# A change to a kernel

A Trainium2 kernel in Tile. Each change is traced through the code before it is run; then its result is given, and at the end why.

## The inputs

From the reference program:

~~~python
D_MODEL = 1024
BATCH = 1
SEQ = 256
DEPTH = 2
CHUNK = 64
Q_BLOCK = 128
NORM_EPS = 1e-6
POOL_WIDTH = D_MODEL // 4
POOL_GROUPS = 4
POOL_GROUP_DIM = POOL_WIDTH // POOL_GROUPS
POOL_WINDOWS = (2, 4, 8, 16)
CONV_WIDTH = D_MODEL // 4
CONV_K = 3
SGU_WIDTH = D_MODEL // 4
SGU_GROUPS = 4
SGU_GROUP_DIM = SGU_WIDTH // SGU_GROUPS
SGU_SEG = 128
DIFF_HEADS = 4
DIFF_QK_DIM = 64
DIFF_V_DIM = 2 * DIFF_QK_DIM
ATTN_WIDTH = DIFF_HEADS * DIFF_V_DIM
REL_BUCKETS = 32
REL_MAX_DIST = 128
N_SOFTMAX_MAPS = 2 * DIFF_HEADS
N_BRANCH = 4
D_FF = 2816
N_EXPERTS = 8
TOP_K = 2
D_FF_EXPERT = 3584
N_DENSE = (DEPTH + 1) // 2
N_MOE = DEPTH // 2
OFF_POOL = 0
OFF_CONV = OFF_POOL + POOL_WIDTH
OFF_SGU = OFF_CONV + 3 * CONV_WIDTH
OFF_ATTN = OFF_SGU + 2 * SGU_WIDTH
OFF_GATE = OFF_ATTN + 3 * ATTN_WIDTH
IN_COLS = OFF_GATE + N_BRANCH * D_MODEL
kernel_name = "hybrid_pool_conv_sgu_diffattn_moe"
~~~

The reference program's inputs, by name, type and shape:

~~~text
x: float32 [1, 256, 1024]
rel_bias: float32 [32, 8]
norm1_g: float32 [2, 1024]
w_in: float32 [2, 1024, 7168]
pool_w: float32 [2, 4, 64, 64]
pool_scale: float32 [2, 256]
conv_w: float32 [2, 3, 256]
sgu_ln_g: float32 [2, 256]
sgu_w: float32 [2, 4, 128, 128]
sgu_b: float32 [2, 4, 128]
q_norm_g: float32 [2, 64]
k_norm_g: float32 [2, 64]
diff_lambda: float32 [2, 4, 64]
subln_g: float32 [2, 128]
w_branch_pool: float32 [2, 256, 1024]
w_branch_conv: float32 [2, 256, 1024]
w_branch_sgu: float32 [2, 256, 1024]
w_branch_attn: float32 [2, 512, 1024]
w_out: float32 [2, 1024, 1024]
norm2_g: float32 [2, 1024]
ffn_w_gate_up: float32 [1, 1024, 5632]
ffn_w_down: float32 [1, 2816, 1024]
router_w: float32 [1, 1024, 8]
moe_w_gate_up: float32 [1, 8, 1024, 7168]
moe_w_down: float32 [1, 8, 3584, 1024]
~~~

## The kernel

This version passes the check below. Parts that the changes do not touch are left out, as marked.

~~~python
import math
from contextlib import ExitStack
import numpy as np
import concourse.bass as bass
import concourse.tile as tile
from concourse import mybir
from concourse._compat import with_exitstack
F32 = mybir.dt.float32
F32R = mybir.dt.float32r
I32 = mybir.dt.int32
U32 = mybir.dt.uint32
AF = mybir.ActivationFunctionType
OP = mybir.AluOpType
AX = mybir.AxisListType
S = 256
D = 1024
KT = 8
HEADS = 4
OFF_POOL, OFF_CONV, OFF_SGU, OFF_ATTN, OFF_GATE = 0, 256, 1024, 1536, 3072
IN_COLS = 7168
D_FF = 2816
FE = 3584
# ... lines 23 to 29 stand in the diff
RAW_MORE = 3
AHEAD = 4
HL_BUFS = 6
@with_exitstack
def trunk(ctx: ExitStack, tc: tile.TileContext, x, rel_bias, norm1_g, w_in, pool_w, pool_scale,
          conv_w, sgu_ln_g, sgu_w, sgu_b, q_norm_g, k_norm_g, diff_lambda, subln_g,
          w_branch_pool, w_branch_conv, w_branch_sgu, w_branch_attn, w_out, norm2_g,
          ffn_w_gate_up, ffn_w_down, router_w, moe_w_gate_up, moe_w_down,
          c_bucket, c_count, out):
    nc = tc.nc
    mm = nc.tensor.matmul
    V = nc.vector
    A = nc.scalar
    const = ctx.enter_context(tc.tile_pool(name="const", bufs=1))
    rawp = ctx.enter_context(tc.tile_pool(name="raw", bufs=RAW_BUFS))
    hlp = ctx.enter_context(tc.tile_pool(name="hl", bufs=HL_BUFS))
    psm = ctx.enter_context(tc.tile_pool(name="psm", bufs=4, space=bass.MemoryType.PSUM))
    dram = ctx.enter_context(tc.tile_pool(name="scratch", bufs=1, space=bass.MemoryType.DRAM))
    ctx.enter_context(tc.manual_schedule())
    def cols(w, c0):
        return (w[:, c0:c0 + 256].rearrange("(k p) c -> p k c", p=128), (8, 256))
    def rows(w, r0):
        return (w[r0:r0 + 256, :].rearrange("(k p) c -> p k c", p=128), (2, 1024))
    def wide(w, half, c0):
        return (w[half * 512:half * 512 + 512, c0:c0 + 512].rearrange("(k p) c -> p k c", p=128), (4, 512))
    blocks = []
    for l in range(2):
        def gates(b):
            return [cols(w_in[l], OFF_GATE + b * D + 256 * i) for i in range(4)]
        def projection(w):
            return [rows(w[l], 256 * i) for i in range(w.shape[1] // 256)]
        def branch(b, w):
            g = gates(b)
            return g[:1] + projection(w) + g[1:]
        blocks += [cols(w_in[l], OFF_ATTN + 256 * i) for i in range(5)]
        blocks += [cols(w_in[l], OFF_POOL), cols(w_in[l], OFF_ATTN + 256 * 5)]
        blocks += [cols(w_in[l], OFF_CONV + 256 * i) for i in range(3)]
        blocks += branch(0, w_branch_pool)
        blocks += [cols(w_in[l], OFF_SGU + 256), cols(w_in[l], OFF_SGU)]
        blocks += branch(1, w_branch_conv) + branch(2, w_branch_sgu) + branch(3, w_branch_attn)
        blocks += projection(w_out)
        if l == 0:
            n = D_FF // 256
            for j in range(n + 1):
                if j < n:
                    blocks += [cols(ffn_w_gate_up[0], 256 * j), cols(ffn_w_gate_up[0], D_FF + 256 * j)]
                if j:
                    blocks += [rows(ffn_w_down[0], 256 * (j - 1))]
    GE = FE // 512
# ... lines 79 to 85 stand in the diff
    def expert_blocks(paired=frozenset()):
        for i in range(NG + 1):
            if i < NG:
                e, j = divmod(i, GE)
                for c0 in (512 * j, FE + 512 * j):
                    blocks.extend(later(wide, moe_w_gate_up, e, half, c0) for half in range(2))
                if e in paired:
                    plain.add(2 * len(blocks) - 3)
            if i:
                e, j = divmod(i - 1, GE)
                if i == NG:
                    blocks.extend(later(wide, moe_w_down, e, j, c0) for c0 in (0, 512))
                else:
                    blocks.extend(later(rows, moe_w_down, e, 512 * j + r0) for r0 in (0, 256))
    dense_blocks = len(blocks)
    more = {}
    expert_blocks(PAIRED)
    pos = {"prep": 0, "use": 0}
    ready = {}
    raw = {}
    fetched = set()
    def fetch(u):
        i, half = divmod(u, 2)
        if u in fetched:
            return
        src, (a, c) = blocks[i]
        if callable(src):
            src = src()
        hs = slice(half * a // 2, (half + 1) * a // 2)
        if half == 0:
            n = (i - dense_blocks) % (RAW_BUFS + RAW_MORE)
            pool = more["p"] if i >= dense_blocks and n >= RAW_BUFS else rawp
            raw[i] = pool.tile([128, a, c], F32, tag="raw", name="raw")
        if i < 2 or i >= len(blocks) - 4:
            fetched.add(u)
            nc.sync.dma_start(raw[i][:, hs], src[:, hs])
        else:
            fetched.update((u, u + 1))
            nc.sync.dma_start(raw[i], src)
    def prep(u, later=None):
        fetch(u)
        i, half = divmod(u, 2)
        a, c = blocks[i][1]
        t = raw[i][:, half * a // 2:(half + 1) * a // 2]
        if u in plain:
            ready[u] = (t, None)
            return
        h = hlp.tile([128, a // 2, c], F32R, tag="h", name="wh")
        lo = hlp.tile([128, a // 2, c], F32R, tag="l", name="wl")
        A.copy(h, t)
        ready[u] = (h, lo)
        def low(E=V):
            E.tensor_sub(lo, t, h.bitcast(F32))
        if later is None:
            low()
        else:
            later.append(low)
    def prep_to(u, later=None):
        while pos["prep"] <= u:
            prep(pos["prep"], later)
            pos["prep"] += 1
    def nxt():
        u = pos["use"]
        pos["use"] += 1
        prep_to(min(u + AHEAD, 2 * len(blocks) - 1))
        return ready.pop(u)
    def mm3(o, lh, ll, rh, rl, start, stop):
        mm(o, lh, rh, start=start, stop=False, skip_group_check=True)
        mm(o, lh, rl, start=False, stop=False, skip_group_check=True)
        mm(o, ll, rh, start=False, stop=stop, skip_group_check=True)
    loaded = {"set": None}
    TANH_SETS = ("exp_and_others", "gelu_and_others", "silu_and_others")
    def act_set(*names):
        if loaded["set"] not in names:
            A.preload_act_table_set(names[0])
            loaded["set"] = names[0]
    LN_EXP = "natural_log_exp_and_others"
    psa = {}
    def bank(tag="mm"):
        return (psm if tag == "mm" else psa["p"]).tile([128, 512], F32, tag=tag, name=tag)
# ... lines 166 to 181 left out
    V.tensor_scalar(ident, jp, 0.0, None, op0=OP.is_equal)
# ... lines 183 to 186 left out
    g2c = cv[:, 24:32]
    dense = ExitStack()
    dw = dense.enter_context(tc.tile_pool(name="dense", bufs=1))
    psa["p"] = dense.enter_context(tc.tile_pool(name="psa", bufs=4, space=bass.MemoryType.PSUM))
# ... lines 191 to 196 left out
    oneh = dw.tile([32, 384], F32, tag="at", name="oneh")
# ... lines 198 to 210 left out
    def rsqrt(name, ss, n, r2=None, first=G, pool=dw):
# ... lines 212 to 216 left out
        first.tensor_scalar(v, ss, 1.0 / n, EPS, op0=OP.mult, op1=OP.add)
        V.tensor_scalar(r.bitcast(I32), v.bitcast(I32), -0.5, float(0x5F3759DF), op0=OP.mult, op1=OP.add)
# ... lines 219 to 227 left out
    def norm_in(b, g):
        for k in (2 * b, 2 * b + 1):
            A.activation(xh[:, k], hT[:, k], AF.Copy, scale=g[:, k:k + 1])
            V.scalar_tensor_tensor(xl[:, k], hT[:, k], g[:, k:k + 1], xh[:, k].bitcast(F32),
                                   op0=OP.mult, op1=OP.subtract)
    def norm_sq(src=None):
        for b in range(4):
            sqs[b] = work(b)
            A.activation(sqs[b], v2(src[b]) if src else hT[:, 2 * b:2 * b + 2], AF.Square)
# ... lines 237 to 240 left out
    def norm_a():
        ps = bank()
# ... lines 243 to 245 left out
        nr["tok"] = rsqrt("n", ps[:, 0:2], D, first=V)
    def norm_b():
        ps = bank()
# ... lines 249 to 251 left out
    def cm_block(ps, mid=None):
        for half in range(2):
# ... lines 254 to 256 left out
            for kk in range(4):
                k = half * 4 + kk
                for n in range(2):
                    c = slice(n * 128, n * 128 + 128)
                    mm3(ps[:, n * S:n * S + S], h[:, kk, c], lo[:, kk, c], xh[:, k], xl[:, k],
                        k == 0 and n == 0, k == KT - 1)
    def tm_block(ps, mid=None):
        for half in range(2):
            first = pos["use"] == 0
# ... lines 266 to 268 left out
            if first:
                ki = [(kk, i, slice(i * 128, i * 128 + 128)) for kk in range(4) for i in range(2)]
                for kk, i, t in ki:
                    mm(ps[:, i * S:i * S + S], xh[:, kk, t], h[:, kk], start=kk == 0 and i == 0, stop=False,
                       skip_group_check=True)
                    mm(ps[:, i * S:i * S + S], xl[:, kk, t], h[:, kk], start=False, stop=False,
                       skip_group_check=True)
                for kk, i, t in ki:
                    mm(ps[:, i * S:i * S + S], xh[:, kk, t], lo[:, kk], start=False, stop=False,
                       skip_group_check=True)
                continue
            for kk in range(4):
                k = half * 4 + kk
                for i in range(2):
                    t = slice(i * 128, i * 128 + 128)
                    mm3(ps[:, i * S:i * S + S], xh[:, k, t], xl[:, k, t], h[:, kk], lo[:, kk],
                        k == 0 and i == 0, k == KT - 1)
    def row_block(accs, yh, yl, k0, first, last, hook=None):
        def part(b, k, w):
            for n in range(2):
                c = slice((2 * b + n) * 128, (2 * b + n + 1) * 128)
                mm3(accs[b][:, n * S:n * S + S], w[0][:, 0, c], w[1][:, 0, c], yh[:, k0 + k], yl[:, k0 + k],
                    first and n == 0 and k == 0, last and k == 1)
# ... lines 292 to 299 left out
        ps = xin[b] = bank("ac")
# ... lines 301 to 304 left out
    def x_split(b):
        src = v2(xin[b])
        for n in range(2):
            A.activation(xh[:, 2 * b + n], src[:, n], AF.Copy, scale=cv[:, 2 * b + n:2 * b + n + 1])
        for n in range(2):
            k = 2 * b + n
            V.scalar_tensor_tensor(xl[:, k], src[:, n], cv[:, k:k + 1], xh[:, k].bitcast(F32),
# ... lines 312 to 316 left out
        ps = bank()
# ... lines 318 to 320 left out
    ps = bank()
# ... lines 322 to 332 left out
    def back(t):
        (part, (step, n)) = t.ap
        return bass.AP(tensor=t.tensor, offset=t.offset + (n - 1) * step, ap=[part, [-step, n]])
    bias = dw.tile([128, 8, 256], F32, name="bias")
    ps = bank()
# ... lines 338 to 345 left out
    def place_bias():
        nc.gpsimd.dma_start(bias, bass.AP(tensor=relb.tensor, offset=relb.offset + 1,
# ... lines 348 to 351 left out
        ps = bank()
        nc.tensor.transpose(ps[:, 0:128], vrow, ident)
        V.tensor_copy(cv[:, 16:128], ps[:, 16:128])
    def token_mix(l, done):
# ... lines 356 to 360 left out
        def loads():
            dl = dw.tile([128, 4, 64], F32, tag="g1", name="dl")
            nc.gpsimd.dma_start(dl, bass.AP(tensor=diff_lambda.tensor, offset=diff_lambda.offset + l * 256,
# ... lines 364 to 366 left out
            pw = dw.tile([128, 2, 128], F32, tag="at", name="pw")
# ... lines 368 to 370 left out
            for s in range(2):
                h = slice(s * 64, s * 64 + 64)
                nc.gpsimd.dma_start(pw[h, :, h], pool_w[l, s:4:2].rearrange("t c d -> c t d"))
                nc.gpsimd.dma_start(sb[h], bass.AP(tensor=sgu_b.tensor, offset=sgu_b.offset + (l * 4 + s) * 128,
                                                   ap=[[0, 64], [256, 2], [1, 128]]))
            nc.gpsimd.dma_start(lg, bass.AP(tensor=sgu_ln_g.tensor, offset=sgu_ln_g.offset + l * 256,
# ... lines 377 to 427 left out
        def qk_flip(b):
            def f():
# ... lines 430 to 437 left out
                else:
                    A.activation(o, v2(ps), AF.Copy, scale=small["kg"])
            return f
        def va_evac(b):
            def f(ps):
                for i in range(2):
                    A.activation(va[:, i, b * 256:b * 256 + 256], ps[:, i * S:i * S + S], AF.Copy,
                                 scale=nr["tok"][:, i:i + 1])
# ... lines 446 to 448 left out
        def att_s(h):
            def f():
# ... lines 451 to 455 left out
                for (a, z), q, n in ((halves[0], slice(128, 256), 256), (halves[1], slice(0, 128), 128)):
                    for m in range(2):
                        r = slice(m * 64, m * 64 + 64)
                        mm(pss[m][:, a:z], qk[0][r, h, q], qk[1][r, h, 0:n], start=True, stop=True)
                for m in range(2):
                    for i, (a, z) in enumerate(halves):
# ... lines 462 to 465 left out
                for m in range(2):
                    for i, (a, z) in enumerate(halves):
# ... lines 468 to 471 left out
        def att_d(h):
            def f():
# ... lines 474 to 476 left out
                for i, (a, z) in enumerate(halves):
                    V.tensor_scalar(e[:, 1, a:z], e[:, 1, a:z], sm[:, 1, i:i + 1], None, op0=OP.mult)
                for i, (a, z) in enumerate(halves):
# ... lines 480 to 483 left out
        def att_t(h):
            def f():
                e = att[h]
                ps = bank()
                for j, c in enumerate((256, 0, 128)):
                    nc.tensor.transpose(ps[:, j * 128:j * 128 + 128], e[:, 0, c:c + 128], ident)
                at = dw.tile([128, 384], F32, tag="at", name="at")
# ... lines 491 to 494 left out
        def att_o(h):
            def f():
# ... lines 497 to 500 left out
                c = slice(h * 128, h * 128 + 128)
# ... lines 502 to 520 left out
        def att_split(p):
            def f():
# ... lines 523 to 530 left out
                A.activation(h, v2(ps), AF.Copy, scale=small["sg"])
# ... lines 532 to 535 left out
        def split(key, src):
            ys[key] = (dw.tile([128, 2, S], F32R, tag="ysh", name="ysh"),
                       dw.tile([128, 2, S], F32R, tag="ysl", name="ysl"))
            A.copy(ys[key][0], src)
            V.tensor_sub(ys[key][1], src, ys[key][0].bitcast(F32))
        def pool_evac(ps):
            for i, n in enumerate(("pa", "p2", "p4")):
# ... lines 543 to 545 left out
        def pool_sums():
            e = 16 + S
            lo, hi = slice(0, 64), slice(64, 128)
            pa, p2, p4 = w["pa"], w["p2"], w["p4"]
            pd = w["pd"] = work(3)
            def take(part, t, src, win):
                V.tensor_mul(pd[part, t, 0:16], src[part, t, 16:32], count[part, t])
                V.scalar_tensor_tensor(pd[part, t, 16:], src[part, t, 32:], 1.0 / win, pa[part, t, 32:],
# ... lines 554 to 563 left out
        def pool_mix():
# ... lines 565 to 567 left out
            for t in range(2):
                A.activation(w["pd"][:, t], ps[:, t * S:t * S + S], AF.Copy, scale=psc[:, t:t + 1])
# ... lines 570 to 595 left out
        def v_evac(ps):
            vn = w["vn"] = work(1)
            act_set("gelu_and_others")
            for i in range(2):
                A.activation(vn[:, i], ps[:, i * S:i * S + S], AF.Gelu, scale=nr["tok"][:, i:i + 1],
# ... lines 601 to 635 left out
        def gate_evac(b, j):
            def f(ps):
# ... lines 638 to 642 left out
                A.activation(g, g, AF.Tanh, scale=0.5)
# ... lines 644 to 681 left out
        for h, i in enumerate((7, 11, 15, 19)):
# ... lines 683 to 686 left out
        for p, t in enumerate(((20, 21, 22), (24, 25, 26))):
# ... lines 688 to 690 left out
        for i in side:
            side[i].sort(key=lambda f: 0 if "att_t" in f.__qualname__ else 1)
# ... lines 693 to 698 left out
        def block(f, kind=cm_block, first=(), last=()):
            ps = bank()
            kind(ps)
            for s in first:
# ... lines 703 to 707 left out
        def gates(b, y):
            for j in range(4):
                block(gate_evac(b, j), first=[lambda: merged_split(0)] if b == 3 and j == 3 else ())
# ... lines 711 to 716 left out
        block(qk_evac(0), tm_block, first=() if l else (lambda: norm_sq(xin),), last=(loads,) if l else ())
        block(qk_evac(1), tm_block, first=() if l else (x_keep,))
# ... lines 719 to 737 left out
    def residual(accs, scale, done):
        def f(b):
            V.scalar_tensor_tensor(hT[:, 2 * b:2 * b + 2], v2(accs[b]), scale, hT[:, 2 * b:2 * b + 2],
# ... lines 741 to 751 left out
    def ffn(done):
# ... lines 753 to 773 left out
        for j in range(n + 1):
            if j < n:
                pg = bank()
                cm_block(pg, (lambda: scaled(*first)) if j == 1 else None)
# ... lines 778 to 783 left out
                else:
                    first = pg, pu
# ... lines 786 to 789 left out
    moe = ctx.enter_context(ExitStack())
    rwg = const.tile([128, KT, NE], F32, name="rwg")
    nc.gpsimd.dma_start(rwg, router_w[0].rearrange("(k p) e -> p k e", p=128))
    V.tensor_mul(rwg, rwg, g2c[:, :, None].to_broadcast([128, KT, NE]))
    iota8 = const.tile([128, NE], F32, name="iota8")
    nc.gpsimd.iota(iota8, pattern=[[1, NE]], base=0, channel_multiplier=0, allow_small_or_imprecise_dtypes=True)
    tri = const.tile([128, 128], F32, name="tri")
    V.tensor_scalar(tri, jp, 0.0, None, op0=OP.is_gt)
    slots = const.tile([128, 128], F32, name="slots")
    nc.gpsimd.iota(slots, pattern=[[1, 128]], base=0, channel_multiplier=0, allow_small_or_imprecise_dtypes=True)
# ... lines 800 to 816 left out
    def tok_hi(half, i):
        c = slice(half * 512, half * 512 + 512)
        A.copy(th[:, i, c], tok[half, i])
    def tok_lo(half, i):
        c = slice(half * 512, half * 512 + 512)
        V.tensor_sub(tl[:, i, c], tok[half, i], th[:, i, c].bitcast(F32))
    def tok_sq(half, i, s):
        A.activation(s.rearrange("p n t -> p (n t)"), tok[half, i], AF.Square, accum_out=ssq[:, half, i:i + 1])
    def routed(b):
        if b:
            logits(b - 1)
        if b == 2:
            to_tokens(0)
        if b == 3:
            for i in range(2):
                tok_hi(0, i)
                tok_lo(0, i)
            for i in range(2):
                tok_sq(0, i, work(i))
    token_mix(1, routed)
    logits(3)
    to_tokens(1)
    for i in range(2):
        tok_hi(1, i)
    for i in (1, 0):
        tok_sq(1, i, work(i))
    h2 = const.tile([128, 2, D], F32, tag="h", name="h2")
    def tok_keep(half, i):
        A.copy(h2[:, i, half * 512:half * 512 + 512], tok[half, i])
    tok_keep(1, 1)
    lg = const.tile([128, 2, NE], F32, name="lg")
    V.tensor_copy(lg, tok["l"][:, 0:16].rearrange("p (i e) -> p i e", i=2))
    top = const.tile([128, 2, 8], F32, name="top")
    idx = const.tile([128, 2, 8], U32, name="idx")
    idf = const.tile([128, 2, 2], F32, name="idf")
    msk = const.tile([128, 2, 2, NE], F32, name="msk")
    M = const.tile([128, 2, NE], F32, name="M")
    for i in range(2):
        V.max(top[:, i], lg[:, i, 0:8])
        V.max_index(idx[:, i], top[:, i], lg[:, i, 0:8])
    V.tensor_copy(idf, idx[:, :, 0:2])
    for i in range(2):
        V.tensor_tensor(msk[:, i], iota8[:, None, :].to_broadcast([128, 2, NE]),
                        idf[:, i, :, None].to_broadcast([128, 2, NE]), op=OP.is_equal)
    V.tensor_add(M, msk[:, :, 0], msk[:, :, 1])
    keep_warm(K1)
    pp = bank()
    mm(pp[:, 0:8], tri, M[:, 0], start=True, stop=False, skip_group_check=True)
    mm(pp[:, 8:16], ones, M[:, 0], start=False, stop=False, skip_group_check=True)
    mm(pp[:, 8:16], tri, M[:, 1], start=False, stop=True, skip_group_check=True)
    posm = const.tile([128, 2, NE], F32, name="posm")
    V.tensor_scalar(posm, M, -4096.0, 4096.0, op0=OP.mult, op1=OP.add)
    V.tensor_add(posm, posm, pp[:, 0:16].rearrange("p (i e) -> p i e", i=2))
    keep_warm(K2)
    dense.close()
    if RAW_MORE:
        more["p"] = moe.enter_context(tc.tile_pool(name="more", bufs=RAW_MORE, reuse_waits="tile"))
    md = moe.enter_context(tc.tile_pool(name="moe", bufs=1, reuse_waits="tile"))
    psy = moe.enter_context(tc.tile_pool(name="psy", bufs=2, space=bass.MemoryType.PSUM))
    sel = {}
    fold = md.tile([128, 64], F32, name="fold")
    def one_hot(p, src, paired=frozenset()):
        s = md.tile([128, 2, 256], F32R, tag="sel", name="sel")
        for i in range(2):
            for a in range(2):
                o, of = s[:, i, a * 128:a * 128 + 128], slots
                if 2 * p + a in paired:
                    o, of = o.rearrange("p (d t) -> p d t", d=2), slots[:, None, 0:64].to_broadcast([128, 2, 64])
                V.tensor_scalar(o, of, src[:, i, 2 * p + a:2 * p + a + 1], None, op0=OP.is_equal)
        return s
    XH, XL, mixed = {}, {}, {}
    def gather_tiles(p, paired=frozenset()):
        XH[p] = md.tile([128, KT, 256], F32R, tag="gxh", name="gxh")
        places = [e for e in (2 * p, 2 * p + 1) if e not in paired]
        if len(places) < 2:
            mixed[p] = md.tile([128, 2, KT, 128], F32R, tag="gxl", name="gxl")
            for e in places:
                XL[e] = mixed[p][:, 0]
        else:
            mixed.pop(p, None)
            XL[p, 2] = md.tile([128, KT, 256], F32R, tag="gxl", name="gxl")
            for a in range(2):
                XL[2 * p + a] = XL[p, 2][:, :, a * 128:a * 128 + 128]
    def gather(p):
# ... lines 901 to 907 stand in the diff
            k = 2 * kk + n
            c = slice(k * 128, k * 128 + 128)
            o = ps[:, n * 256:n * 256 + 256]
            for i in range(2):
                mm(o, th[:, i, c], s[:, i], start=(n == 0 and i == 0), stop=False, skip_group_check=True)
# ... lines 913 to 919 stand in the diff
            if not paired & {2 * p, 2 * p + 1}:
# ... lines 921 to 927 stand in the diff
                                       XH[p][:, k, c].bitcast(F32), op0=OP.mult, op1=OP.subtract)
    st = md.tile([128, 2, 2], F32, name="st")
    tab = md.tile([128, 2, NE, 2], F32, name="tab")
    sel[0] = one_hot(0, posm)
    for i in range(2):
        tok_lo(1, i)
    G.tensor_sub(st[:, 0], top[:, :, 1], top[:, :, 0])
# ... lines 935 to 941 stand in the diff
    V.reciprocal(st[:, 1], st[:, 1])
    V.tensor_mul(st[:, 0], st[:, 0], st[:, 1])
    for i in range(2):
        V.tensor_scalar(msk[:, i, 0], msk[:, i, 0], st[:, 1, i:i + 1], None, op0=OP.mult)
        V.scalar_tensor_tensor(tab[:, i, :, 1], msk[:, i, 1], st[:, 0, i:i + 1], msk[:, i, 0],
                               op0=OP.mult, op1=OP.add)
        G.tensor_copy(tab[:, i, :, 0], r[:, i:i + 1].to_broadcast([128, NE]))
    prep_to(pos["use"] + HL_BUFS - 1)
    for half, i in ((0, 0), (0, 1), (1, 0)):
# ... lines 951 to 960 stand in the diff
            for i in range(2):
                mm(ps[:, 2 * a:2 * a + 2], sf[:, i, a * 128:a * 128 + 128], tab[:, i, 2 * p + a],
                   start=(a == 0 and i == 0), stop=(i == 1), skip_group_check=True)
        V.tensor_copy(rw, ps[:, 0:4].rearrange("p (a c) -> p a c", a=2))
        for a in range(2):
            slot_rw[2 * p + a] = rw[:, a]
    def pair_flip(p):
        sf = sel[p].bitcast(F32)
        ps = psy.tile([128, 512], F32, tag="tr", name="tr")
        for a in range(2):
            for i in range(2):
                nc.tensor.transpose(ps[:, a * 256 + i * 128:a * 256 + i * 128 + 128],
                                    sf[:, i, a * 128:a * 128 + 128], ident)
        t = md.tile([128, 2, 256], F32R, tag="selt", name="selt")
        A.copy(t, ps.rearrange("p (a t) -> p a t", a=2))
        for a in range(2):
            ST[2 * p + a] = t[:, a]
    most = md.tile([128, 1], F32, name="most")
    mosti = md.tile([128, 1], I32, name="mosti")
    posp = md.tile([128, 2, NE], F32, name="posp")
    tabp = md.tile([128, 2, NE, 2], F32, name="tabp")
    tabs = [tab, tabp]
# ... lines 983 to 989 stand in the diff
        key = md.tile([128, NE], F32, name="key")
        rank = md.tile([128, n], F32, name="rank")
        R = md.tile([128, n, n], F32, name="R")
# ... lines 993 to 1027 stand in the diff
        p, a = divmod(e, 2)
        xa = slice(a * 128, a * 128 + 128)
        res = []
        for w in range(2):
            ps = bank()
            for part in range(4):
                h, lo = nxt()
                if w == 0 and part == 1:
                    do_split()
                if w and part == 2:
                    tr = fold_half(0, res.pop())
                for kk in range(2):
                    k = part * 2 + kk
                    if lo is None:
                        mm(ps, XH[p][:, k, xa].bitcast(F32), h[:, kk], start=False, stop=False, skip_group_check=True)
                        continue
                    mm(ps, XH[p][:, k, xa], h[:, kk], start=k == 0, stop=False, skip_group_check=True)
                    mm(ps, XH[p][:, k, xa], lo[:, kk], start=False, stop=k == KT - 1, skip_group_check=True)
            t = md.tile([128, 512], F32, tag="ta", name="tg")
            A.activation(t, ps, AF.Copy, scale=slot_rw[e][:, 0:1])
            res.append(t)
        return tr, res[0]
    def fold_half(w, t, ps=None):
        ps = psy.tile([128, 512], F32, tag="tr", name="tr") if ps is None else ps
        for j in range(4):
            mm(ps[:, w * 256 + j * 64:w * 256 + j * 64 + 64], t[:, j * 128:j * 128 + 128], fold,
               start=True, stop=True)
        return ps
    def flip_act2(gu, tag):
        ps = fold_half(1, gu[1], gu[0])
        t = gu[1][:, 0:256].rearrange("p (j t) -> p j t", j=4)
        v = ps.rearrange("p (w j t) -> p w j t", w=2, j=4)
        act_set("silu_and_others")
        A.activation(t, v[:, 0], AF.Silu)
        V.tensor_mul(t, v[:, 1], t)
        ab = md.tile([128, 4, 128], F32R, tag=tag, name="a") if isinstance(tag, str) else tag
        def split_act():
            A.copy(ab[:, :, 0:64], t)
            V.tensor_sub(ab[:, :, 64:128], t, ab[:, :, 0:64].bitcast(F32))
        todo.append(split_act)
        return ab, None
    todo = []
    def do_split():
        while todo:
            todo.pop()()
    def up(e, hooks={}, hold=False):
        p, a = divmod(e, 2)
        xa = slice(a * 128, a * 128 + 128)
        res = []
        tg = {}
        def gate():
            tg[0] = md.tile([128, 512], F32, tag="yh" if hold else "ta", name="ta")
            act_set("silu_and_others")
            A.activation(tg[0], res[0], AF.Silu, scale=slot_rw[e][:, 0:1])
        def act():
            V.scalar_tensor_tensor(tg[0], res[1], slot_rw[e][:, 0:1], tg[0], op0=OP.mult, op1=OP.mult)
            return tg[0]
        for w in range(2):
            ps = bank()
            res.append(ps)
            for part in range(4):
                h, lo = nxt()
                if 4 * w + part in hooks:
                    hooks[4 * w + part]()
                if w == 0 and part == 1:
                    do_split()
                for kk in range(2):
                    k = part * 2 + kk
                    mm3(ps, XH[p][:, k, xa], XL[e][:, k], h[:, kk], lo[:, kk], k == 0, k == KT - 1)
            if w == 0 and not hold:
                gate()
        if hold:
            return lambda: (gate(), act())[1]
        return act()
    def flip_act(ta, tags=("ah", "al")):
        ps = psy.tile([128, 512], F32, tag="tr", name="tr")
        for j in range(4):
            nc.tensor.transpose(ps[:, j * 128:j * 128 + 128], ta[:, j * 128:j * 128 + 128], ident)
        ah, al = (md.tile([128, 4, 128], F32R, tag=t, name="a") for t in tags)
        A.copy(ah, ps.rearrange("p (j t) -> p j t", j=4))
        V.tensor_sub(al, ps.rearrange("p (j t) -> p j t", j=4), ah.bitcast(F32))
        return ah, al
    def down(e, j, ah, al, hooks, early=()):
        if j == 0:
            yacc[e] = [psy.tile([128, 512], F32, tag=f"y{n}", name="y", bufs=1) for n in range(2)]
        def product(o, f, wh, wl, start, stop):
            if al is None:
                mm(o, ah[:, f], wh, start=start, stop=False, skip_group_check=True)
                mm(o, ah[:, f], wl, start=False, stop=stop, skip_group_check=True)
            else:
                mm3(o, ah[:, f], al[:, f], wh, wl, start, stop)
        if e == NE - 1 and j == GE - 1:
            for n in range(2):
                for f in (0, 2):
                    h, lo = nxt()
                    for k in range(2):
                        product(yacc[e][n], f + k, h[:, k], lo[:, k], False, f + k == 3)
                y_out(e, n)
            for n in range(2):
                finish(n)
            return
        for f in range(4):
            if f in hooks and f in early:
                hooks.pop(f)()
            h, lo = nxt()
            if f in hooks:
                hooks[f]()
            for n in range(2):
                c = slice(n * 512, n * 512 + 512)
                product(yacc[e][n], f, h[:, 0, c], lo[:, 0, c], j == 0 and f == 0, j == GE - 1 and f == 3)
    YS = {}
    def y_out(e, n):
        if n == 0:
            YS[e] = (md.tile([128, D], F32R, tag="yh", name="yh"), md.tile([128, D], F32R, tag="yl", name="yl"))
        w = slot_rw[e][:, 1:2]
        yh, yl = YS[e]
        if e == NE - 1 and n:
            YS["f"] = md.tile([128, 512], F32, tag="ta", name="yf")
            A.activation(YS["f"], yacc[e][n], AF.Copy, scale=w)
            return
        c = slice(n * 512, n * 512 + 512)
        A.activation(yh[:, c], yacc[e][n], AF.Copy, scale=w)
        V.scalar_tensor_tensor(yl[:, c], yacc[e][n], w, yh[:, c].bitcast(F32), op0=OP.mult, op1=OP.subtract)
    def scatter(e, part, ps=None):
        yh, yl = YS[e]
        n, i = divmod(part, 2)
        c = slice(n * 512, n * 512 + 512)
        ps = psy.tile([128, 512], F32, tag="tr", name="tr") if ps is None else ps
        if e == NE - 1 and n:
            mm(ps, ST[e][:, i * 128:i * 128 + 128].bitcast(F32), YS["f"], start=True, stop=True)
        else:
            mm(ps, ST[e][:, i * 128:i * 128 + 128], yh[:, c], start=True, stop=False)
            mm(ps, ST[e][:, i * 128:i * 128 + 128], yl[:, c], start=False, stop=True)
        V.tensor_add(h2[:, i, c], h2[:, i, c], ps)
    o2 = out[0].rearrange("(i p) d -> p i d", p=128)
    def finish(n):
        c = slice(n * 512, n * 512 + 512)
        for i in range(2):
            scatter(NE - 1, 2 * n + i, bank())
            (A if i else nc.sync).dma_start(o2[:, i, c], h2[:, i, c])
# ... lines 1168 to 1174 stand in the diff
                return flip_act2(ta, "ah" if i % 2 == 0 else mixed[p][:, 1, 0:4])
            return flip_act(ta, ("gxh", "gxl") if last else ("ah", "al"))
        for i in range(NG + 1):
            e, j = divmod(i, GE)
            hooks = {}
            if i == 0:
# ... lines 1181 to 1187 stand in the diff
                ta = up(e, {2: meta, 6: flip0})
            elif i < NG:
                ta = up2(e) if e in paired else up(e)
# ... lines 1191 to 1198 stand in the diff
                        sel[p] = one_hot(p, src, paired)
                    if j == 5:
                        pair_meta(p)
                    if j == GE - 1:
                        gather_tiles(p, paired)
                        gather_part(p, 0, paired)
                        gather_part(p, 1, paired)
                        hooks = {1: lambda: gather_part(p, 2, paired), 3: lambda: gather_part(p, 3, paired)}
# ... lines 1207 to 1214 stand in the diff
                    def last_flip():
                        acts[i] = flip(i, ta, True)
                        do_split()
                    hooks[1 if e in paired else 2] = last_flip
                down(e1, j1, *acts.pop(i - 1), hooks, (1,) if i == NG - 1 and e in paired else ())
                if i < NG - 1:
                    acts[i] = flip(i, ta)
                if j1 == GE - 1 and e1 < NE - 1:
                    for n in range(2):
                        y_out(e1, n)
    experts(posp, PAIRED)
    over = nc.values_load(mosti[0:1, 0:1], min_val=0, max_val=S + 64)
    with tc.If(over > 128):
        expert_blocks()
        pos2 = md.tile([128, 2, NE], F32, name="pos2")
# ... lines 1230 to 1236 stand in the diff
    moe.close()
_INS = ['x', 'rel_bias', 'norm1_g', 'w_in', 'pool_w', 'pool_scale', 'conv_w', 'sgu_ln_g', 'sgu_w', 'sgu_b',
        'q_norm_g', 'k_norm_g', 'diff_lambda', 'subln_g', 'w_branch_pool', 'w_branch_conv', 'w_branch_sgu',
        'w_branch_attn', 'w_out', 'norm2_g', 'ffn_w_gate_up', 'ffn_w_down', 'router_w', 'moe_w_gate_up',
        'moe_w_down']
_OUTS = [((1, 256, 1024), 'float32')]
def _shape_constants():
    edges = (8, 12, 16, 23, 32, 46, 64, 91)
    bucket = np.zeros((32, 384), np.float32)
    for c in range(383):
        rel = c - 255
        n = abs(rel)
        b = n if n < 8 else 7 + sum(n >= x for x in edges)
        bucket[b + (16 if rel > 0 else 0), c] = 1.0
    count = np.zeros((128, 2, 16), np.float32)
    for t in range(2):
        for s in range(2):
            w = 2 << (2 * t + s)
            count[s * 64:s * 64 + 64, t] = np.float32(1.0) / np.minimum(np.arange(16) + 1, w).astype(np.float32)
    return {'c_bucket': bucket, 'c_count': count}
def kernel(**inputs):
    import concourse.bacc as _bacc
    from concourse.bass_utils import run_bass_kernel_spmd as _run
    nc = _bacc.Bacc("TRN2", target_bir_lowering=False, num_devices=1)
    given = {n: inputs[n] for n in _INS}
    given.update(_shape_constants())
    arrays, args = {}, []
    for name, a in given.items():
        a = np.ascontiguousarray(a)
        arrays[f"in_{name}_dram"] = a
        args.append(nc.dram_tensor(f"in_{name}_dram", a.shape, mybir.dt.from_np(a.dtype), kind="ExternalInput").ap())
    for i, (shape, dtype) in enumerate(_OUTS):
        args.append(nc.dram_tensor(f"out_{i}_dram", shape, mybir.dt.from_np(np.dtype(dtype)),
                                   kind="ExternalOutput").ap())
    with tile.TileContext(nc) as tc:
        trunk(tc, *args)
    r = _run(nc, [arrays], core_ids=[0])
    return r.results[0]["out_0_dram"]
~~~

## The check

Each version is built for the chip and then run in the instruction-level simulator with its race detector on. The run must end, and the outputs must be finite and agree with the reference within bounds. A version can fail by a data race, a semaphore race, a deadlock, NaN or inf, wrong values, a read of memory that it has not written, or a refusal by the build. The simulator fills memory that was never written with NaN and refuses most reads of bytes that still belong to an earlier tile. Tile gives a tile its slot at its first write; tiles of one tag take their slots in the order in which the code first writes them, while other ready work may be reordered; a deadlock over slots is found when the kernel is built. The race detector takes semaphore waits and drains, with what follows from them, as order. Queue order serves between TensorE's matmuls and transposes, except in the row-tile case below; on another engine it does not order a compute instruction's write after an earlier compute instruction's read, whatever the distance. It also counts as data races, when nothing orders them, two engines on one PSUM bank and 32-partition quadrant, reads included; two matmuls from different row tiles of one tiling mode into one bank and quadrant; and two Pool instructions in which different Q7 cores both read or both write the same 16 partitions, the cores being counted from each operand's start partition. A wait on an engine's compute instruction covers its earlier compute instructions. Most reads of SBUF or PSUM bytes last written under another tensor's name are refused, padding included.

## Change 1, to the kernel above

~~~diff
--- before.py
+++ after.py
@@ -23,7 +23,7 @@
 NE = 8
 EPS = 1e-6
 NEG = -1e30
-PAIRED = frozenset((2, 4, 7))
+PAIRED = frozenset((1, 3, 5, 7))
 RAW_BUFS = 9
 K1 = 4
 K2 = 5
@@ -79,7 +79,7 @@
     NG = NE * GE
     place = {}
     def of_place(w, e):
-        return w[0, e] if e < 2 else w[0, bass.ds(place[e], 1)].rearrange("o r c -> (o r) c")
+        return w[0, e] if e < 1 else w[0, bass.ds(place[e], 1)].rearrange("o r c -> (o r) c")
     def later(kind, w, e, *where):
         return (lambda: kind(of_place(w, e), *where)[0], kind(w[0, 0], *where)[1])
     plain = set()
@@ -901,7 +901,7 @@
         gather_tiles(p)
         for kk in range(4):
             gather_part(p, kk)
-    def gather_part(p, kk, paired=frozenset()):
+    def gather_part(p, kk, paired=frozenset(), which=(0, 1)):
         s = sel[p]
         ps = bank()
         for n in range(2):
@@ -913,7 +913,8 @@
                 mm(o, tl[:, i, c], s[:, i], start=False, stop=(i == 1), skip_group_check=True)
         for n in range(2):
             k = 2 * kk + n
-            A.activation(XH[p][:, k], ps[:, n * 256:n * 256 + 256], AF.Copy, scale=g2c[:, k:k + 1])
+            c = slice(which[0] * 128, which[-1] * 128 + 128)
+            A.activation(XH[p][:, k, c], ps[:, n * 256:n * 256 + 256][:, c], AF.Copy, scale=g2c[:, k:k + 1])
         for n in range(2):
             k = 2 * kk + n
             o = ps[:, n * 256:n * 256 + 256]
@@ -921,7 +922,7 @@
                 V.scalar_tensor_tensor(XL[p, 2][:, k], o, g2c[:, k:k + 1], XH[p][:, k].bitcast(F32),
                                        op0=OP.mult, op1=OP.subtract)
                 continue
-            for a in range(2):
+            for a in which:
                 two = 2 * p + a in paired
                 c = slice(a * 128 + 64 * two, a * 128 + 128)
                 V.scalar_tensor_tensor(XH[p][:, k, c] if two else XL[2 * p + a][:, k], o[:, c], g2c[:, k:k + 1],
@@ -935,7 +936,9 @@
     G.tensor_add(ssq[:, 0], ssq[:, 0], ssq[:, 1])
     r = rsqrt("t", ssq[:, 0], D, pool=md)
     G.tensor_mul(st[:, 0], st[:, 0], r)
-    gather(0)
+    gather_tiles(0, PAIRED)
+    for kk in range(4):
+        gather_part(0, kk, PAIRED, (0,))
     act_set("exp_and_others", LN_EXP)
     A.activation(st[:, 0], st[:, 0], AF.Exp)
     V.tensor_scalar(st[:, 1], st[:, 0], 1.0, None, op0=OP.add)
@@ -951,10 +954,10 @@
         tok_keep(half, i)
     slot_rw = {}
     ST = {}
-    def pair_meta(p):
+    def pair_meta(p, ordered=True):
         s = sel[p]
         sf = s.bitcast(F32)
-        tab = tabs[p > 0]
+        tab = tabs[ordered]
         ps = psy.tile([128, 512], F32, tag="tr", name="tr")
         rw = md.tile([128, 2, 2], F32, tag="rw", name="rw", bufs=2)
         for a in range(2):
@@ -983,7 +986,7 @@
     spare = md.tile([128, NE], F32, name="spare")
     ranki = md.tile([128, NE], I32, name="ranki")
     def order_experts():
-        n = NE - 2
+        n = NE - 1
         pc = psy.tile([128, 512], F32, tag="tr", name="tr")
         mm(pc[:, 0:8], ones, M[:, 0], start=True, stop=False)
         mm(pc[:, 0:8], ones, M[:, 1], start=False, stop=True)
@@ -993,35 +996,35 @@
         t = md.tile([128, n, n], F32, name="Rt")
         V.tensor_add(fold, ident[:, 0:64], ident[:, 64:128])
         V.scalar_tensor_tensor(key, pc[:, 0:8], 8.0, iota8, op0=OP.mult, op1=OP.subtract)
-        k = key[:, 2:]
+        k = key[:, 1:]
         V.tensor_tensor(t, k[:, None, :].to_broadcast([128, n, n]), k[:, :, None].to_broadcast([128, n, n]),
                         op=OP.is_gt)
         V.tensor_reduce(rank, t, axis=AX.X, op=OP.add)
-        for r, e in enumerate(sorted(range(2, NE), key=lambda e: e in PAIRED)):
-            V.tensor_scalar(R[:, e - 2], rank, float(r), None, op0=OP.is_equal)
+        for r, e in enumerate(sorted(range(1, NE), key=lambda e: e in PAIRED)):
+            V.tensor_scalar(R[:, e - 1], rank, float(r), None, op0=OP.is_equal)
         def ordered(out, src):
             V.tensor_tensor(t, R, src[:, None, :].to_broadcast([128, n, n]), op=OP.mult)
             V.tensor_reduce(out, t, axis=AX.X, op=OP.add)
+        ordered(key[:, 1:], iota8[:, 1:])
+        V.tensor_copy(ranki[:, 1:], key[:, 1:])
         yield
-        ordered(key[:, 2:], iota8[:, 2:])
-        V.tensor_copy(ranki[:, 2:], key[:, 2:])
-        V.tensor_copy(spare[:, 0:2], pc[:, 0:2])
-        ordered(spare[:, 2:], pc[:, 2:8])
+        V.tensor_copy(spare[:, 0:1], pc[:, 0:1])
+        ordered(spare[:, 1:], pc[:, 1:8])
         for e in PAIRED:
             V.tensor_scalar(spare[:, e:e + 1], spare[:, e:e + 1], 64.0, None, op0=OP.add)
         V.tensor_reduce(most, spare, axis=AX.X, op=OP.max)
         V.tensor_copy(mosti, most)
         yield
-        V.tensor_copy(posp[:, :, 0:2], posm[:, :, 0:2])
+        V.tensor_copy(posp[:, :, 0:1], posm[:, :, 0:1])
         V.tensor_copy(tabp, tab)
         for i in range(2):
-            ordered(posp[:, i, 2:], posm[:, i, 2:])
+            ordered(posp[:, i, 1:], posm[:, i, 1:])
         yield
         for i in range(2):
-            ordered(tabp[:, i, 2:, 1], tab[:, i, 2:, 1])
+            ordered(tabp[:, i, 1:, 1], tab[:, i, 1:, 1])
     def places():
-        for e in range(2, NE):
-            place[e] = nc.values_load(ranki[0:1, e:e + 1], engines=(mybir.EngineType.SP,), min_val=2, max_val=NE - 1)
+        for e in range(1, NE):
+            place[e] = nc.values_load(ranki[0:1, e:e + 1], engines=(mybir.EngineType.SP,), min_val=1, max_val=NE - 1)
     acts = {}
     yacc = {}
     def up2(e):
@@ -1168,7 +1171,6 @@
     def experts(src, paired):
         first = src is posp
         steps = None
-        mixed.clear()
         def flip(i, ta, last=False):
             if i // GE in paired:
                 p = i // GE // 2
@@ -1181,7 +1183,7 @@
                 hold = up(e, {}, True)
             elif i == 1:
                 def meta():
-                    pair_meta(0)
+                    pair_meta(0, not first)
                     acts["t"] = hold()
                 def flip0():
                     acts[0] = flip_act(acts["t"])
@@ -1191,8 +1193,14 @@
             if i < NG:
                 if 1 <= j <= 4 and e:
                     scatter(e - 1, j - 1)
-                if e % 2 == 0 and j == 5:
+                if e % 2 == 0 and j == 5 and (e or not first):
                     pair_flip(e // 2)
+                if i == 6 and first:
+                    pair_flip(0)
+                    pair_meta(0)
+                    for kk in range(2):
+                        gather_part(0, kk, paired, (1,))
+                    hooks = {1: lambda: gather_part(0, 2, paired, (1,)), 3: lambda: gather_part(0, 3, paired, (1,))}
                 if e % 2 == 1 and e + 1 < NE:
                     p = e // 2 + 1
                     if j == 2:
@@ -1207,8 +1215,9 @@
             if 2 <= i < 6 and first:
                 steps = steps or order_experts()
                 next(steps, None)
-            if i == 6 and first:
+            if i == 5 and first:
                 places()
+                sel[0] = one_hot(0, src, paired)
             if i:
                 e1, j1 = divmod(i - 1, GE)
                 if i == NG - 1:
@@ -1230,7 +1239,6 @@
         V.tensor_scalar(pos2, posp, -128.0, None, op0=OP.add)
         for e in PAIRED:
             V.tensor_scalar(pos2[:, :, e:e + 1], posp[:, :, e:e + 1], -64.0, None, op0=OP.add)
-        tabs[0] = tabp
         sel[0] = one_hot(0, pos2)
         gather(0)
         experts(pos2, frozenset())
~~~

### Trace

Step 1. Hunks in order.
- `PAIRED` becomes {1, 3, 5, 7}, and `of_place` uses `place[e]` from e = 1.
- `gather_part` gains `which`. It narrows the ScalarE copy into `XH` and the loop over a. Buffers: tags `gxh` and `gxl`, and a `bank()`.
- The first gather becomes `gather_tiles(0, PAIRED)` plus four parts for place 0 only.
- `pair_meta` picks `tabs[ordered]`.
- `order_experts` goes from 6 to 7 experts, and the first yield moves after `ranki`. `places` loads 7 registers.
- `mixed.clear()` goes.
- `meta` passes `not first`. `pair_flip(0)`, a second `pair_meta(0)` and the place-1 gather come at i = 6.
- `places()` moves to i = 5, with a new `sel[0]`.
- `tabs[0] = tabp` goes.

Step 2. Weight addresses. GE = 3584 // 512 = 7, so NG = 56 and expert 1 starts at i = 7. Each trip uses 8 half-blocks in `up`, or in `up2`, which also runs `nxt()` over two w and four parts, and 4 in `down`. `nxt` preps to `u + AHEAD` with AHEAD = 4. Is `place[1]` set before `src = src()` for up(7)? The first such prep falls in `down` of trip 6, and `places()` runs in trip 5 before its `down`. `ranki[:, 1:]` is written at the first `next(steps, None)`, in trip 2. All of columns 1 to 7 are written and only those are loaded. This closes for the printed callers of `fetch`.

Step 3. `order_experts` with n = 7. `t`, `R` are [128, 7, 7] and `rank` is [128, 7]. `R[:, e - 1]` runs over 0..6. The sorted order is 2, 4, 6, 1, 3, 5, 7, so ranks 0..6 are all given out. `ordered(key[:, 1:], iota8[:, 1:])` overwrites `key` after `rank` has been formed from it. `ordered(spare[:, 1:], pc[:, 1:8])` multiplies `R` in SBUF with one PSUM input, which the Trainium skill's PSUM page allows (at most one tensor input from PSUM). `pc` has tag `tr`, which has two slots. It is taken in trip 2, flip(2) takes the next, and `spare` reads `pc` in trip 3 before flip(3). This closes.

Step 4. `posp` is written in trip 4 and `tabp` in trips 4 and 5. `sel[0] = one_hot(0, src, paired)` follows `next(steps, None)` in trip 5, so `posp` is ready. The old `sel[0]` was read by the first gather and by `pair_meta(0, not first)` in the trip-1 hook, both earlier in the code. Columns 128:256 of the new one become two copies of 64 slots. The next `sel`, for pair 1, is taken at j = 2 of expert 1, i = 9, after the trip-6 readers. Closed.

Step 5. The first gather. With paired {1, ...}, `places` = [0], so `mixed[0]` is [128, 2, 8, 128] and `XL[0] = mixed[0][:, 0]`. With `which` = (0,), c is 0:128; `XH[0]` gets its first half and `XL[0]` all eight k. `up(0)` reads only `XH[0][:, k, 0:128]` and `XL[0][:, k]`. In trip 6 `which` = (1,) gives c = 128:256 for the copy and 192:256 for the in-place low part. These bytes are disjoint from what up(6) reads. Nothing unwritten is read here.

Step 6. `rw` has two slots. `pair_meta(0, False)` uses `tab`, and the second, in trip 6, uses `tabp`. The third comes at i = 12 and reuses the first's slot, whose readers are finished by then, because `slot_rw` has pointed at the second since trip 6. In the fallback `not first` is True, giving `tabp`; this replaces the removed `tabs[0] = tabp`. That removal is sound.

Step 7. `mixed` with odd paired experts. The flip for a paired expert is
`return flip_act2(ta, "ah" if i % 2 == 0 else mixed[p][:, 1, 0:4])` with `p = i // GE // 2`.
For expert 1, i runs 7..13 and p = 0. Trips 7, 9, 11 and 13 place the activation in `mixed[0][:, 1, 0:4]`. Trip 7: `mixed[0]` is still held, and down(7) in trip 8 reads it. Trip 11 likewise, read in trip 12. Both are fine.

Step 8. Trip 13, the last of expert 1: e = 1, j = 6. Is `mixed[0]` still the owner of the `gxl` slot when flip(13) writes it? In the code's order:
- `up2(1)` reads `XH[0]`.
- `if e % 2 == 1 and e + 1 < NE` holds with p = 1, and j == GE - 1 holds, so `gather_tiles(1, paired)` runs. Expert 3 is paired, so `places` = [2] and `mixed[1]` is a new tile, tag `gxl`, in pool `md` with bufs=1.
- `gather_part(1, 0, paired)` writes `XL[2][:, k]` by `V.scalar_tensor_tensor`. This is the first write of `mixed[1]`, and it takes the slot there.
- down(12) runs with the hooks for parts 2 and 3.
- `acts[13] = flip(13, ta)`: 13 is odd, p = 0, so `A.copy(ab[:, :, 0:64], t)` and `V.tensor_sub(ab[:, :, 64:128], ...)` write `mixed[0][:, 1, 0:4]`, the older tile. They run from `todo` in trip 14.
- down(13) in trip 14 reads `ah` from that older tile.

So the older tile's last accesses come after the newer tile's first write, and the tag has a single slot.

Step 9. What follows from that. `mixed[1]` may be written only once `mixed[0]` is released, and that needs down(13)'s matmuls. Those need split_act's `V.tensor_sub`, which stands on VectorE behind the waiting write into `mixed[1]`; the kernel runs under `tc.manual_schedule()`, so the order is the code's. TensorE closes a second loop: up(14) reads `XL[2]`, part of `mixed[1]`, and stands before down(13) on TensorE. The cycle exists whatever the timing.

Step 10. Did the old PAIRED meet this? Experts 2 and 4 were paired and even, so the next `gather_tiles` came a whole expert later, at i = 27 and 41, after their flips (14..20, 28..34) had been read. Expert 7 has no following gather, as `e + 1 < NE` fails. Under the new set, i = 13, 27 and 41 are all odd and all end a pair, so the collision occurs three times. Nothing in the diff moves the flip or pops `mixed[0]` into another buffer.

Step 11. Remaining places. `gather(0)` in the fallback goes through `mixed.pop(0, None)`, and `flip` with an empty set never indexes `mixed`; removing `mixed.clear()` is harmless. The hooks of trip 6 go to down(5) with keys 1 and 3, both within f = 0..3. `ST[0]` and `ST[1]` are set in trip 6, before the scatter of trip 8.

Step 12. Weighing. The only fault found is the `gxl` slot at trip 13: the first write of `mixed[1]` needs a release that later instructions of the same tile must supply. It is certain on every schedule and lies in slot assignment, so it would be met before any run. A refusal of the late access to an overtaken tile is the less likely form. The forecast is a deadlock over slots, found at build.

Verdict before the run: it deadlocks (chance of passing: 5 in 100).

### Result

The version deadlocked.

~~~text
DeadlockException: Deadlock detected!
Tile gxl_10050 (needed by I-10062, InstTensorScalarPtr from kernel.py::928) is waiting for a slot of tag 'gxl' (without tag= or offset=, a tile's tag is its name) of pool 'moe' (bufs=1); all of that tag's slots are held by gxl_7958.
Tile mm_10153 (needed by I-10160, InstMatmult from kernel.py::153) is waiting for a slot of tag 'mm' (without tag= or offset=, a tile's tag is its name) of pool 'psm' (bufs=4); all of that tag's slots are held by mm_10051, mm_10066, mm_10095, mm_10128.
Tile raw_10398 (needed by I-10399, InstDMACopy from kernel.py::124) is waiting for a slot of tag 'raw' (without tag= or offset=, a tile's tag is its name) of pool 'more' (bufs=3); all of that tag's slots are held by raw_10081, raw_10114, raw_10369.
If the tiles on a line above must be live at the same time, raise bufs= for their tag or give some of them another tag.
  line 1279, in kernel: with tile.TileContext(nc) as tc:
~~~

## Trying a fix

Step 8 found this fault and step 9 its loop: gxl_10050 is mixed[1], first written at line 928 in trip 13, and gxl_7958 is mixed[0], which flip(13) still needs. The waits of mm_10153 and raw_10398 are likely consequences. Trips 27 and 41 repeat it.

~~~diff
--- before.py
+++ after.py
@@ -1175,5 +1175,6 @@
             if i // GE in paired:
                 p = i // GE // 2
-                return flip_act2(ta, "ah" if i % 2 == 0 else mixed[p][:, 1, 0:4])
+                own = i % 2 == 0 or (i % GE == GE - 1 and not last)
+                return flip_act2(ta, "ah" if own else mixed[p][:, 1, 0:4])
             return flip_act(ta, ("gxh", "gxl") if last else ("ah", "al"))
         for i in range(NG + 1):
~~~

Trips 13, 27 and 41 now use tag ah, so the last access to the old mixed tile is down(11), or its counterpart, before the next gather. The previous ah tile is read by down(12) before trip 14 writes the new one, so one slot suffices. Trip 55 keeps mixed[3], because last_flip splits inside down(54), which still reads ah. No space is added. The risk left is a second fault in the reordered early trips, hidden until now. Chance of passing: 88 in 100.

The patched version passed the check.

The passing run confirms that no slot deadlock was left behind the first; it was not run on a chip. The patch cures the fault and keeps the new pairing. It gives up the alternation of buffers in trips 13, 27 and 41: the split of act 13 waits for down(12)'s reads of `ah`, and flip(14) for down(13)'s. The `not last` exception was not tested alone.

## Why change 1 failed

The deciding rule, from the check's statement and the message: a tile takes its slot at its first write, so with one buffer the newer tile's first write waits for every use of the older one, and it deadlocks where such a use itself stands behind that write, by data or, as here under `tc.manual_schedule()`, in an engine's fixed order.

The line `p = i // GE // 2` stands in the first kernel too. There 2 and 4 were paired, so their flips were read well before the gathers at i = 27 and 41, and 7 has no later gather.

On a chip. The build stops while the instructions are being ordered, so no program exists and nothing reaches a chip.

The trace in hindsight. Steps 7 to 9 decided it: the odd trips, the order of first write against flip, and the cycle. Recounted, the collisions at i = 13, 27 and 41 and the old flips 14..20 and 28..34 hold.

The result settles step 12's doubt between a slot deadlock and a refusal of the late access. The patched version bears out the other checks on the path that its run took, among them the `places()` order of step 2 and the removed `mixed.clear()` of step 11. Nothing printed shows whether that run entered the fallback under `tc.If(over > 128)`, so what steps 6 and 11 say of the values there rests on the reading. Step 2 was limited to printed callers of `fetch`; the finding did not rest on left-out lines.

To carry over. When a change alters which loop trips use any part of a tile whose tag has a single slot, run the trips around the first write of the next tile of that tag by hand. Check that every write and read of the old tile comes before the new tile's first write.
